# A change to a kernel

A Trainium2 kernel in Tile. Each change is traced through the code before it is run; then its result is given, and at the end why.

## The inputs

From the reference program:

~~~python
D_MODEL = 1024
BATCH = 1
SEQ = 512
DEPTH = 2
CHUNK = 64
Q_BLOCK = 128
MLA_HEADS = 8
Q_LORA = 384
KV_LORA = 256
QK_NOPE = 64
QK_ROPE = 32
V_HEAD = 64
ROPE_THETA = 10000.0
MLSTM_HEADS = 8
MLSTM_HEAD_DIM = 64
MLSTM_W = MLSTM_HEADS * MLSTM_HEAD_DIM
MLSTM_CONV = 4
D_FF = 2816
FFN_CONV = 3
MLA_W = MLA_HEADS * V_HEAD
IN_SIZES = (Q_LORA, KV_LORA, QK_ROPE,
            MLSTM_W, MLSTM_W, MLSTM_W, MLSTM_W,
            MLSTM_HEADS, MLSTM_HEADS,
            D_MODEL, D_MODEL)
IN_COLS = sum(IN_SIZES)
CTX_LEN = 256
GRID_W = 64
N_MIXERS = 2
N_HEADS = 16
N_KV_HEADS = 4
HEAD_DIM = D_MODEL // N_HEADS
KV_GROUP = N_HEADS // N_KV_HEADS
ROPE_PAIRS_PER_AXIS = HEAD_DIM // 4
CONV_WIDTH = 31
CONV_PAD = CONV_WIDTH // 2
D_FF_2 = (((8 * D_MODEL + 2) // 3 + 255) // 256) * 256
N_CONV_LAYERS = (DEPTH + N_MIXERS - 1) // N_MIXERS
N_ATTN_LAYERS = DEPTH // N_MIXERS
N_MOD = 6
EPS = 1e-6
_drawn_inputs = setup_inputs
def setup_inputs(seed=0):
    out = dict(first_inputs(seed))
    for name, value in second_inputs(seed + 1).items():
        if name != "x":
            out[name + "_2"] = value
    return out
def setup_inputs(seed=0):
    import zlib
    import numpy as np
    out = dict(_drawn_inputs(seed))
    spreads = {}
    factors = {'norm_mix_w': 8.0,
     'q_norm_w': 8.0,
     'kv_norm_w': 8.0,
     'mlstm_conv_b': 43.517,
     'mlstm_head_norm_w': 8.0,
     'norm_ffn_w': 5.924,
     'ffn_conv_b': 6.013,
     'final_norm_w': 2.758,
     'conv_b_pw1_2': 27.241,
     'conv_b_dw_2': 8.0,
     'conv_ln_g_2': 13.242,
     'conv_ln_b_2': 64.0,
     'conv_b_pw2_2': 54.486,
     'attn_q_g_2': 8.0,
     'attn_k_g_2': 8.0,
     'b_mod_2': 3.123}
    for name, (base, spread) in spreads.items():
        noise = np.random.default_rng([zlib.crc32(name.encode()), seed]).standard_normal(out[name].shape)
        drawn = base * np.exp(spread * noise) if base else spread * noise
        out[name] = __import__('jax').numpy.asarray(drawn.astype(out[name].dtype))
    for name, factor in factors.items():
        out[name] = (out[name] * factor).astype(out[name].dtype)
    return out
~~~

## The kernel

This version passes the check below. Parts that the changes do not touch are left out, as marked.

~~~python
from contextlib import ExitStack
import numpy as np
import concourse.bass as bass
import concourse.tile as tile
from concourse import mybir
F32 = mybir.dt.float32
F32R = mybir.dt.float32r
I32 = mybir.dt.int32
AF = mybir.ActivationFunctionType
ALU = mybir.AluOpType
AX = mybir.AxisListType
PSUM = bass.MemoryType.PSUM
DRAM = bass.MemoryType.DRAM
D = 1024
T = 512
TC = 256
KD = 8
# ... lines 18 to 21 left out
def _constants():
# ... lines 23 to 38 left out
    ang = np.concatenate([row[:, None] * inv[None, :], col[:, None] * inv[None, :]], axis=1).astype(np.float32)
# ... lines 40 to 42 left out
    lo = (s < 64)[:, None]
# ... lines 44 to 54 left out
class Squares:
# ... lines 56 to 71 left out
    def add(self, sl, src, square=True):
# ... lines 73 to 85 left out
        keys = set(range(sl.start, sl.stop, 256))
# ... lines 87 to 97 left out
        pt = self.net.ps(2 * len(blocks), "nrm", "nm")
# ... lines 99 to 103 left out
class Net:
# ... lines 105 to 114 left out
    def pool(self, stack, name, reuse="tile", **kw):
        return stack.enter_context(self.tc.tile_pool(name=name, bufs=1, reuse_waits=reuse, **kw))
    def open_tags(self, pool, tags):
        self.tag_pool.update({t: (pool, b) for t, b in tags.items()})
    def t(self, tag, name, shape=(128, 512), dt=F32):
        pool, bufs = self.tag_pool[tag]
        return pool.tile(list(shape), dt, name=name, tag=tag, bufs=bufs)
    def st(self, st, tag, name, dt=F32):
        return self.t(tag + st.c, name, (128, st.n), dt)
    def psum(self, **tags):
        self.pstack.close()
# ... lines 126 to 128 left out
    def ps(self, n=512, name="pt", tag="pt"):
        return self.pp.tile([128, n], F32, name=name, tag=tag, bufs=self.pbufs[tag])
    def tiny(self, shape, name, bufs=6, dt=F32):
        return self.tp.tile(list(shape), dt, name=name, tag=name, bufs=bufs)
    def split(self, src, hi, lo):
        nc = self.nc
        nc.scalar.copy(hi, src)
        nc.vector.tensor_tensor(lo, src, hi.bitcast(F32), ALU.subtract)
# ... lines 137 to 143 left out
    def load_x(self, st, k, sl, tag):
        t = self.t(tag, "xr", (128, sl.stop - sl.start))
        self.nc.sync.dma_start(out=t, in_=st.xd[k][:, sl])
        return t
    def spill_x(self, st, name):
        st.xd = [self.spill(t, f"{name}_{k}") for k, t in enumerate(st.x)]
    def wraw(self, src, k0, nk, c0, n, hp=None):
        t = self.wp.tile([128, nk, n], F32, name="wraw", tag="raw", bufs=self.nraw)
        with self.tc.high_priority(offset=self.HP if hp is None else hp):
            self.nc.sync.dma_start(
                out=t, in_=src[k0 * 128:(k0 + nk) * 128, c0:c0 + n].rearrange("(k p) n -> p k n", p=128)
# ... lines 155 to 163 stand in the diff
    def mm3(self, out, quads, first=True, last=True):
        n = len(quads)
        for i, (sh, sl, mh, ml) in enumerate(quads):
            for j, (x, y) in enumerate(((sh, mh), (sh, ml), (sl, mh))):
                self.nc.tensor.matmul(
                    out, lhsT=x, rhs=y,
                    start=first and i == 0 and j == 0, stop=last and i == n - 1 and j == 2,
                )
    def cols(self, src, k0, nk, c0, ncols, key=lambda m: m, raws=(), wide=False):
        units = []
        for i, c in enumerate(range(0, ncols, 256)):
            w = min(256, ncols - c)
            box = list(raws[i:i + 1])
            def raw(c=c, w=w, box=box):
                if not box:
                    box.append(self.wraw(src, k0, nk, c0 + c, w))
                return box[0]
            if wide:
                both = []
                def part(j, raw=raw, w=w, both=both):
                    if not both:
                        both.extend(self.wsplit(raw(), nk, w))
# ... lines 186 to 188 left out
            for j in range(0, w, 128):
                units.append((
                    key((c + j) // 128),
                    lambda raw=raw, j=j: self.wsplit(raw()[:, :, j:j + 128], nk, 128),
                ))
        return units
    def mm(self, unit, act, sl, out, m=128):
        hi, lo = unit
        self.mm3(out, [(hi[:, k, :m], lo[:, k, :m], h[:, sl], l[:, sl]) for k, (h, l) in enumerate(zip(*act))])
    def outs(self, count, acts):
        res = [[] for _ in range(count)]
        for t, act in enumerate(acts):
            n = act[0][0].shape[-1]
            for j in range(count):
                if t == 0:
                    res[j].append(self.ps(n))
                else:
                    if j % 2 == 0:
                        pair = self.ps(n * min(2, count - j), "pq", "pq")
                    res[j].append(pair[:, n * (j % 2):n * (j % 2) + n])
        return res
    def gemm(self, units, acts, ev, parts=None, lead=0, tail=0, group=1, done=None):
# ... lines 211 to 215 left out
        for us, mode in steps:
            us = [(key, load()) for key, load in us]
            if mode == "tail":
                for t, sl in parts:
                    for key, u in us:
                        pt = self.ps(sl.stop - sl.start, "pt")
# ... lines 222 to 239 left out
    def fill(self, n=1):
        while n and self.fillers:
            try:
                next(self.fillers[0])
                n -= 1
            except StopIteration:
                self.fillers.pop(0)
    def finish(self, gen):
        while any(g is gen for g in self.fillers):
# ... lines 249 to 251 left out
        self.kp = self.pool(stack, "const")
# ... lines 253 to 258 left out
        self.psum(pt=6, nm=1)
        self.tag_pool = {}
        self.nraw = 2
        self.nw = 4
# ... lines 263 to 270 left out
    def vectors(self):
# ... lines 272 to 324 left out
            pt = self.ps(128, "vt", "nm")
            nc.tensor.transpose(pt[:, :used], stage[:used], self.ident[:used, :used])
            nc.vector.tensor_copy(vec[:, g * 128:g * 128 + used], pt[:, :used])
        def rest(tag):
            for g in range(1, ng):
                load(g, tag)
                yield
        load(0)
        return rest
    def load_tokens(self, src, st, tag, acc, stage=None):
        nc = self.nc
        st.x = [self.st(st, tag, f"x{k}") for k in range(KD)]
        for tb in range(st.n // 128):
# ... lines 338 to 342 left out
            for q in range(2):
# ... lines 344 to 346 left out
                for j in range(4):
                    dst = st.x[q * 4 + j][:, tb * 128:(tb + 1) * 128]
# ... lines 349 to 364 left out
    def gemv(self, src, bias, outs, sections, tag="gv"):
# ... lines 366 to 390 left out
    def gemv1(self, src, bias, out, sections, tag="gv", width=512):
# ... lines 392 to 415 left out
    def mod_tiles(self, name):
        return [self.kp.tile([128, 8], F32, name=f"{name}{s}") for s in range(6)]
    def start_gemv(self, g):
        self.fillers.append(g)
        return g
# ... lines 421 to 428 left out
        pt = acc.total(sl)
        w = pt.shape[-1]
        r = self.tiny([128, 128], "rsm", bufs=2)[:, :w]
        nc.scalar.activation(r, pt, AF.Sqrt, bias=self.eps, scale=1.0 / width)
# ... lines 433 to 449 left out
    def quad(self, tag, n, name="h"):
        return self.t(tag, name, (128, 4, n), F32R)
# ... lines 452 to 455 left out
    def norm_part(self, st, h, acc, sl, a, b):
# ... lines 457 to 459 left out
        for k in range(KD):
            u = self.t("s" + st.c, "u", (128, w))
            hi, lo = h[0][k][:, sl], h[1][k][:, sl]
# ... lines 463 to 479 left out
    def attn_out(self, yp, sums, dst=None):
        nc = self.nc
        inv = self.tiny([128, 2, 4], "sinv", bufs=2)
        nc.vector.reciprocal(inv, sums)
        rb = self.ps(512, "rb", "b")
        for b in range(4):
            for e in range(2):
                nc.tensor.matmul(
                    rb[64 * e:64 * e + 64, b * 128:(b + 1) * 128], lhsT=inv[:, e, b:b + 1].to_broadcast([128, 64]),
                    rhs=self.ident, start=True, stop=True,
                )
        y = self.t("yt", "y")
        nc.scalar.copy(y, rb)
        nc.vector.tensor_tensor(y, yp, y, ALU.mult)
        hi, lo = dst or (self.t("y", "yh", dt=F32R), self.t("y", "yl", dt=F32R))
        self.split(y, hi, lo)
        return hi, lo
class First(Net):
    def run(self, st, late):
# ... lines 499 to 511 left out
        for k, _ in enumerate(zip(
            self.gemv1(a["ada_w"][0], self.v["ada_b0"], mods[0], (1,), "gs", 1024),
            self.gemv(a["ada_w"][0], self.v["ada_b0"], {0: mods[0]}, (0,), "gs"),
            strict=True,
        )):
# ... lines 517 to 530 left out
        for l in range(2):
# ... lines 532 to 544 left out
            if self.stop == f"ffn{l}":
                if l == 0:
                    mstack.close()
                gstack.close()
                return rstack
        gstack.close()
        self.spill_x(st, "x1")
        self.h0 = h
        return rstack
    def final_normer(self, st):
# ... lines 555 to 558 left out
        def final(sl, acc):
            r = self.rstd(acc, sl, D)
            for k in range(KD):
# ... lines 562 to 566 left out
    def start2(self, st, late):
        rstack, gstack = ExitStack(), ExitStack()
        self.open_tags(self.pool(rstack, "xf", side="right"), dict(x=8, f=8))
        self.open_tags(self.pool(gstack, "gv", side="right"), dict(gvw=3))
        for _ in late("s"):
# ... lines 572 to 578 left out
        gstack.close()
        self.h0 = self.norm(st, acc, *self.mod_cols(0, 0, 0))
        self.spill_x(st, "x1")
        return rstack
    def wide_psum(self):
        for g in self.gen2:
            self.finish(g)
        self.pstack.close()
        self.gstack.close()
        self.psum(pt=4, pq=2, nm=2)
# ... lines 589 to 592 left out
                     for l in range(2)]
    def mod_cols(self, l, j, t):
        m = self.mods2[l][t]
        i = 0 if j == 0 else 3
        return self.scale_cols(m[i + 1], self.norm_g(l, 2 * j), f"acol{t}"), m[i]
    def norm_g(self, l, j):
        return self.v[f"ng{l}"][:, 8 * j:8 * j + 8]
    def pos_tables(self):
        nc, a = self.nc, self.a
        pi = self.kp.tile([128, 4], I32, name="posi")
# ... lines 603 to 610 stand in the diff
        tp = 2 * np.pi
        c1 = 6.28125
        c2 = float(np.round((tp - c1) * 2 ** 20) / 2 ** 20)
        c3 = float(np.float32(tp - c1 - c2))
        nc.vector.tensor_scalar(n, ang, float(1 / tp), magic, ALU.mult, ALU.add)
        nc.vector.tensor_scalar(n, n, magic, None, ALU.subtract)
        for c in (c1, c2, c3):
            nc.vector.scalar_tensor_tensor(ang, n, -c, ang, ALU.mult, ALU.add)
        self.sin = self.kp.tile([128, 4, 16], F32, name="sin")
        self.cos = self.kp.tile([128, 4, 16], F32, name="cos")
        nc.scalar.activation(self.sin, ang, AF.Sin)
        nc.scalar.activation(self.cos, ang, AF.Sin, scale=0.5)
        nc.vector.tensor_tensor(self.cos, self.cos, self.cos, ALU.mult)
        nc.vector.tensor_scalar(self.cos, self.cos, -2.0, 1.0, ALU.mult, ALU.add)
    def rope(self, x, heads, tb=None):
        nc = self.nc
        bs = slice(0, 4) if tb is None else slice(tb, tb + 1)
        nb = bs.stop - bs.start
        x1, x2 = x[:, :, :, 0:16], x[:, :, :, 16:32]
        shp = [128, nb, heads, 16]
        cos = self.cos[:, bs, None, :].to_broadcast(shp)
        sin = self.sin[:, bs, None, :].to_broadcast(shp)
        t = self.tiny([128, 4] + shp[1:], "scr", bufs=2)
        nc.vector.tensor_tensor(t[:, 0], x1, cos, ALU.mult)
        nc.gpsimd.tensor_tensor(t[:, 1], x2, sin, ALU.mult)
        nc.vector.tensor_tensor(t[:, 2], x2, cos, ALU.mult)
        nc.gpsimd.tensor_tensor(t[:, 3], x1, sin, ALU.mult)
        nc.vector.tensor_tensor(x1, t[:, 0], t[:, 1], ALU.subtract)
        nc.vector.tensor_tensor(x2, t[:, 2], t[:, 3], ALU.add)
    def mixer(self, l, st, h, gate, gen, nxt, raws):
        nc, a = self.nc, self.a
        hh, hl = h
# ... lines 643 to 647 left out
        def ev_c(lst, nm, wname, tag):
            def f(m, t, sl, pt):
# ... lines 650 to 655 left out
                hi = self.t(tag, nm + "h", dt=F32R)
                lo = self.t(tag, nm + "l", dt=F32R)
                nc.scalar.activation(hi, pt, AF.Copy, scale=w)
                nc.vector.scalar_tensor_tensor(lo, pt, w, hi.bitcast(F32), ALU.mult, ALU.subtract)
                lst.append((hi, lo))
            return f
        rst = {}
        def rms_tok(nm, width, scale):
# ... lines 664 to 669 left out
            r = self.tiny([128, 8], "r" + nm, bufs=2)
            nc.scalar.activation(r, pt, AF.Sqrt, bias=self.eps, scale=1.0 / width)
# ... lines 672 to 682 left out
        raw = self.wp.tile([128, KD, 96], F32, name="wmisc", tag="raw", bufs=self.nraw)
        with self.tc.high_priority(offset=self.HP):
# ... lines 685 to 698 left out
        pt = self.ps(128, "krp", "nm")
        for tb in range(4):
# ... lines 701 to 704 left out
        pt = self.ps(512, "krp", "nm")
        for tb in range(4):
# ... lines 707 to 709 left out
        for i in range(2):
            kh, kl = self.kT[i]
# ... lines 712 to 715 left out
        for g in range(2):
            raw = self.wraw(w_uq, 0, 3, g * 384, 384)
# ... lines 718 to 721 left out
            for tb in range(4):
                ts = slice(tb * 128, (tb + 1) * 128)
# ... lines 724 to 731 left out
            raw = self.wraw(w_ukv, 0, 2, g * 512, 512)
            u = self.wsplit(raw, 2, 512)
            kv = self.t("kv8", "kvtok", (128, 4, 512))
            for tb in range(4):
                ts = slice(tb * 128, (tb + 1) * 128)
# ... lines 737 to 741 left out
        self.psum(pt=2, a=2, b=2, c=1)
# ... lines 743 to 773 left out
        for cg in range(2):
            raw = self.wraw(w_in, 0, KD, 1696 + cg * 256, 256)
            us = [self.wsplit(raw[:, 0:4], 4, 256), self.wsplit(raw[:, 4:8], 4, 256)]
            for tb in range(4):
                ts = slice(tb * 128, (tb + 1) * 128)
# ... lines 779 to 798 left out
        def ev_bl(m, t, sl, pt):
# ... lines 800 to 805 left out
            hi = self.t("f", "mh", dt=F32R)
            lo = mlo[m // 4][:, m % 4]
# ... lines 808 to 818 left out
    def mla(self, qt, kvt):
        nc = self.nc
        out = []
        def prep(j):
            q, kv, hg = qt[j // 2], kvt[j // 2], 2 * (j % 2)
            qk = []
            for e in range(2):
                h = hg + e
                kh, kl = self.kT[e]
# ... lines 828 to 833 left out
                kp = self.ps(512, "kp", "b")
# ... lines 835 to 839 left out
        def scores(j, pr, qk, sums):
            pts = [[self.t("f", "pth", (128, 2, 256)) for _ in range(pr + 1)] for _ in range(2)]
            for o in range(2):
# ... lines 843 to 845 left out
                for e in range(2):
                    qh, ql, kh, kl = qk[e]
                    sp = self.ps(n, "sp", "a")
# ... lines 849 to 857 left out
                    for i in range(pr + 1):
                        w = min(2, qb + 1 - 2 * i)
                        dst = pts[e][i][:, :w, o * 128:o * 128 + 128]
# ... lines 861 to 866 left out
        def values(j, pr, pts, yp):
            kv, hg = kvt[j // 2], 2 * (j % 2)
# ... lines 869 to 880 left out
        for j in range(4):
            sums = self.tiny([128, 2, 4], "sums", bufs=3)
# ... lines 883 to 890 left out
                        self.yp = self.ps(512, "yp", "c")
# ... lines 892 to 896 left out
    def mlstm(self, l, gates, qk, vx, so):
# ... lines 898 to 903 left out
        nc.scalar.activation(t3, t3, AF.Exp, scale=-1.0)
        nc.scalar.activation(t3, t3, AF.Ln, bias=1.0)
# ... lines 906 to 917 left out
        ws = self.t("qT", "wsr", (8, 4, 128))
# ... lines 919 to 931 left out
        nc.scalar.activation(bf, bf, AF.Exp, scale=-2.0)
        nc.vector.tensor_scalar(mm, mm, -1.0, None, ALU.mult)
        nc.vector.tensor_scalar(ws, ws, 0.125, None, ALU.mult)
        pt = self.ps(64, "gw", "b")
# ... lines 936 to 953 left out
        for c in range(4):
# ... lines 955 to 969 left out
            pr = self.ps(512, "pr", "c")
# ... lines 971 to 999 left out
            if c < 3:
                kt = self.ps(512, "kt", "b")
# ... lines 1002 to 1023 left out
        for j in range(4):
            g = self.reload(so[j], self.t("s", "sor"))
            nc.vector.scalar_tensor_tensor(g, ym[j], self.v[f"hn{l}"][:, j:j + 1], g, ALU.mult, ALU.mult)
            hi = self.t("y", "lh", dt=F32R)
            lo = self.t("y", "ll", dt=F32R)
            self.split(g, hi, lo)
            out.append((hi, lo))
        return out
    def ffn(self, l, st, h, gate, step, between=None):
# ... lines 1033 to 1037 left out
        for g0, gn in ((0, 6), (6, 8), (14, 8)):
            acts, held = [], {}
            def conv(m, pt, name):
                w = lambda j: self.v[f"fcw{l}"][:, 44 * j + m:44 * j + m + 1]
                o = self.t("s", name)
                nc.scalar.activation(o, pt, AF.Identity, scale=w(2), bias=self.v[f"fcb{l}"][:, m:m + 1])
                for j in (1, 0):
                    d = 2 - j
                    nc.vector.scalar_tensor_tensor(o[:, d:], pt[:, :T - d], w(j), o[:, d:], ALU.mult, ALU.add)
                return o
            def ev_up(key, t, sl, pt):
# ... lines 1049 to 1056 left out
                hi = self.t("f", "fh", dt=F32R)
                lo = self.t("y", "fl", dt=F32R)
                self.split(g, hi, lo)
                acts.append((hi, lo))
            ua = self.cols(up, 0, KD, g0 * 128, gn * 128, lambda m: ("a", g0 + m))
            uv = self.cols(up, 0, KD, FF + g0 * 128, gn * 128, lambda m: ("v", g0 + m))
            units = [u for pair in zip(ua, uv) for u in pair]
            self.gemm(units, [h], ev_up, parts, lead=0 if g0 else 4)
            last = g0 + gn == 22
            if between and g0 == 6:
                between()
            if last:
                acc = Squares(self, st)
            def ev_down(m, t, sl, pt):
                x = xs[m][:, sl]
                nc.vector.scalar_tensor_tensor(x, pt, gate[:, m:m + 1], x, ALU.mult, ALU.add)
                if last:
                    acc.add(sl, x)
            self.gemm(
                self.cols(down, g0, gn, 0, D), [([t[0] for t in acts], [t[1] for t in acts])], ev_down, parts,
# ... lines 1077 to 1090 stand in the diff
        self.hc0 = self.norm(self.ctx, acc, *self.mod_cols(0, 0, 1))
        self.spill_x(self.ctx, "cx")
        self.conv_weights()
    def run2(self, st, rstack):
        ctx = self.ctx
        streams = [st, ctx]
        wide = [(0, sl) for sl in st.halves]
        col = lambda l, i, t, j: self.post_col(self.mods2[l][t][i], self.norm_g(l, j), t)
        yc = self.conv_in(ctx, self.hc0, self.GROUPS[0])
        hc = self.layer_norm(ctx, *yc, self.new_h(ctx))
        rstack.close()
        yx = self.conv_in(st, self.h0, self.GROUPS[1])
        xstack, hstack = ExitStack(), ExitStack()
        self.open_tags(self.pool(xstack, "xr", side="right"), dict(xr=6))
        self.open_tags(self.pool(hstack, "ln", side="right"), dict(ln=4))
        hx = self.new_h(st, "ln")
        self.layer_norm(st, *yx, hx)
        hc_, step = self.poster(ctx, col(0, 2, 1, 1), self.mod_cols(0, 1, 1), "xr")
        self.conv_out(ctx, hc, None, step)
        hx_, step = self.poster(st, col(0, 2, 0, 1), self.mod_cols(0, 1, 0), "xr")
        self.conv_out(st, hx, wide, step)
        hstack.close()
        xstack.close()
# ... lines 1114 to 1140 stand in the diff
        for tb in range(st.n // 128):
            ts = slice(tb * 128, (tb + 1) * 128)
            for half in range(2):
                pt = self.ps(512, "xt")
                for j in range(4):
                    self.nc.tensor.transpose(pt[:, j * 128:(j + 1) * 128], st.x[half * 4 + j][:, ts], self.ident)
                t = self.t("s", "xt")
                self.nc.scalar.copy(t, pt)
                self.nc.sync.dma_start(out=d[ts, half * 512:(half + 1) * 512], in_=t)
        return d
    def rows(self, col):
        res = []
        for half in range(2):
            pt = self.ps(512, "cb")
            for j in range(4):
                k = half * 4 + j
                self.nc.tensor.matmul(
                    pt[:, j * 128:(j + 1) * 128], lhsT=col[:, k:k + 1].to_broadcast([128, 128]), rhs=self.ident,
                    start=True, stop=True,
                )
            t = self.t("cb", "cb")
            self.nc.scalar.copy(t, pt)
            res.append(t)
        return res
    def post_col(self, gate, g, t):
        c = self.tiny([128, KD], f"pcol{t}", bufs=2)
        self.nc.vector.tensor_tensor(c, gate, g, ALU.mult)
        return c
    def residual(self, st, ys, acc, col, sl, tag, acc2=None):
        nc = self.nc
        r = self.rstd(acc, sl, D)
        for k in range(KD):
            xr = self.load_x(st, k, sl, tag)
            y = ys[k][:, sl]
            nc.vector.scalar_tensor_tensor(y, y, col[:, k:k + 1], r, ALU.mult, ALU.mult)
            nc.vector.tensor_tensor(y, y, xr, ALU.add)
            if acc2:
                acc2.add(sl, y)
    def poster(self, st, col, mod, tag, htag="h"):
        h = []
        sq = []
        def step(ys, sl, acc):
            if not h:
                h.extend(self.new_h(st, htag))
                sq.append(Squares(self, st, pe=True))
                st.x = ys
            if self.stop in ("conv", "attn"):
                return
            self.residual(st, ys, acc, col, sl, tag + st.c, sq[0])
            self.norm_part(st, h, sq[0], sl, *mod)
        return h, step
    def conv_weights(self):
        nc = self.nc
        wdw = self.a["conv_w_dw_2"][0]
        self.wt = self.kp.tile([128, 32, 8], F32, name="wt")
        pt = self.ps(256, "wtp", "nm")
# ... lines 1197 to 1207 left out
    def conv_in(self, s, h, groups):
# ... lines 1209 to 1212 left out
        stack = ExitStack()
# ... lines 1214 to 1217 left out
        ys, held = [], {}
        sums = Squares(self, s, pe=True)
        def taps(i, u):
# ... lines 1221 to 1242 left out
            bias = self.v["bdw"][:, i:i + 1]
# ... lines 1244 to 1275 left out
        nc.scalar.activation(mean, sums.total(slice(0, s.n)), AF.Copy, scale=1.0 / D)
# ... lines 1277 to 1292 left out
    def conv_out(self, s, h, parts, step):
        ys = [None] * KD
# ... lines 1295 to 1305 left out
        if not parts:
            step(ys, slice(0, s.n), acc)
        return ys
    def gated(self, l, streams, hs, parts, g0, gn, tag):
        nc, a = self.nc, self.a
        acts = [([], []) for _ in streams]
        held, quads = {}, []
        def ev(key, t, sl, pt):
# ... lines 1314 to 1321 left out
            if tag == "h":
                i = len(acts[t][0])
                if i % 4 == 0:
                    quads[:] = [self.quad(tag, s.n) for _ in range(2)]
                hi, lo = (q[:, i % 4] for q in quads)
            else:
                hi = self.st(s, tag, "fh", F32R)
                lo = self.st(s, tag, "fl", F32R)
            self.split(u, hi, lo)
            acts[t][0].append(hi)
            acts[t][1].append(lo)
        ua = self.cols(a["ffn_w1_2"][l], 0, KD, g0 * 128, gn * 128, lambda m: ("a", m))
        uv = self.cols(a["ffn_w3_2"][l], 0, KD, g0 * 128, gn * 128, lambda m: ("v", m))
        self.gemm([u for pair in zip(ua, uv) for u in pair], hs, ev, parts, lead=0 if g0 else 4, group=2)
        return acts
    def token_gemm(self, src, k0, nk, half, acts, blocks, hold, ev):
        units = []
        for r in range(0, nk, 4):
            n = min(4, nk - r)
            box = []
            def raw(r=r, n=n, box=box):
                if not box:
                    box.append(self.wraw(src, (k0 + r), n, half * 512, 512))
                return box[0]
            units += [lambda i=i, raw=raw: self.wsplit(raw()[:, i:i + 2], 2, 512) for i in range(0, n, 2)]
# ... lines 1347 to 1349 left out
        us, pts = {}, {}
        for i, b in steps:
            if i not in us:
                us[i] = units[i]()
            if b not in pts:
                pts[b] = self.ps(512, "pt", "pq" if b[0] else "pt")
            wh, wl = us[i]
            hi, lo = acts[b[0]]
            ts = slice(b[1] * 128, (b[1] + 1) * 128)
            self.mm3(
                pts[b], [(hi[2 * i + e][:, ts], lo[2 * i + e][:, ts], wh[:, e], wl[:, e]) for e in range(2)],
                first=i == 0, last=i == nu - 1,
            )
            if i == nu - 1:
                ev(b, half, pts[b])
    def swiglu(self, l, streams, hs, parts, posts, tag, groups, prepare=None):
        nc = self.nc
# ... lines 1367 to 1373 stand in the diff
            last = g0 + gn == 22
            if prepare and not g0:
                prepare()
            def ev(b, half, pt):
                if not g0:
                    y = ys[b, half] = self.t("y" + streams[b[0]].c, "ty")
                    nc.scalar.copy(y, pt)
                    return
                y = ys[b, half]
                nc.vector.tensor_tensor(y, y, pt, ALU.add)
                if last:
                    posts[b[0]].add(b[1], half, y, y)
            for half in range(2):
                self.token_gemm(self.a["ffn_w2_2"][l], g0, gn, half, acts, blocks, gn // 2 if last and half else 0, ev)
        stack.close()
class Last:
    def __init__(self, net, st, rows, xs=None):
# ... lines 1391 to 1394 left out
        self.ss = net.tiny([128, 2, st.n // 128, 2], "ss" + st.c, bufs=2)
        self.y = {}
    def add(self, tb, half, y, out):
        n = self.n
        nc = n.nc
        sq = n.t("jk", "sq")
        nc.scalar.activation(sq, y, AF.Square, accum_out=self.ss[:, 0, tb, half:half + 1])
        out = self.product(out)
        nc.vector.tensor_tensor(out, y, self.rows[half], ALU.mult)
        self.y[tb, half] = out
        if half:
            self.finish(tb)
    def product(self, out):
        return self.n.t("yc", "yc")
    def rms(self, i, tb):
        n = self.n
        nc = n.nc
        r = n.tiny([128, 1], "rms", bufs=4)
        nc.vector.tensor_tensor(r, self.ss[:, i, tb, 0:1], self.ss[:, i, tb, 1:2], ALU.add)
        nc.scalar.activation(r, r, AF.Sqrt, bias=n.eps, scale=1.0 / D)
        nc.vector.reciprocal(r, r)
        return r
    def finish(self, tb):
        n = self.n
        r = self.rms(0, tb)
        for half in range(2):
            y = self.y[tb, half]
            n.nc.vector.scalar_tensor_tensor(y, y, r, self.x[tb, half], ALU.mult, ALU.add)
            n.nc.sync.dma_start(out=n.out[0, tb * 128:(tb + 1) * 128, half * 512:(half + 1) * 512], in_=y)
class Post(Last):
    def __init__(self, net, st, rows, mod, src, dst=None, htag="h", xtag=None):
# ... lines 1426 to 1428 left out
        self.dst = dst
# ... lines 1430 to 1434 left out
    def finish(self, tb):
# ... lines 1436 to 1438 left out
        ts = slice(tb * 128, (tb + 1) * 128)
        if not self.h:
            self.q = [n.quad(self.htag + self.st.c, self.st.n) for _ in range(4)]
            self.h.extend(n.views(self.q))
        r = self.rms(0, tb)
        for half in range(2):
            cs = slice(half * 512, (half + 1) * 512)
            x = n.t("xr", "xr")
            nc.sync.dma_start(out=x, in_=self.src[ts, cs])
            y = self.y[tb, half]
            o = n.t(self.xtag, "xt") if self.xtag else y
            nc.vector.scalar_tensor_tensor(o, y, r, x, ALU.mult, ALU.add)
            if self.dst is not None:
                nc.sync.dma_start(out=self.dst[ts, cs], in_=o)
            sq = n.t("jk", "sq")
            nc.scalar.activation(sq, o, AF.Square, accum_out=self.ss[:, 1, tb, half:half + 1])
            self.x[tb, half] = o
        r = self.rms(1, tb)
        diag = n.tiny([128, 128], "scr", bufs=2)
        nc.scalar.activation(diag, n.ident, AF.Copy, scale=r)
        for half in range(2):
            pt = n.ps(512, "ht", "nm")
            for j in range(4):
                js = slice(j * 128, (j + 1) * 128)
                nc.tensor.matmul(pt[:, js], lhsT=self.x[tb, half][:, js], rhs=diag, start=True, stop=True)
# ... lines 1464 to 1470 stand in the diff
class Attention:
    def __init__(self, net, st):
        self.n = net
        self.st = st
        nc, a, kp = net.nc, net.a, net.kp
        self.gq = kp.tile([128, 2, 64], F32, name="gqk")
        for i, nm in enumerate(("attn_q_g_2", "attn_k_g_2")):
            nc.sync.dma_start(out=self.gq[:, i], in_=a[nm].to_broadcast([128, 64]))
        self.qtok = [[None] * 4 for _ in range(2)]
        self.ktok = [None] * 6
        self.vtok = [None] * 6
    def tables(self):
# ... lines 1483 to 1486 left out
        self.tab = []
        for i in range(2):
            g = self.gq[:, i].rearrange("p (i e) -> p e i", e=2)
            row = []
            for e, tr, nm in ((0, cos, "c0"), (1, sin, "s1"), (0, sin, "s0"), (1, cos, "c1")):
                t = net.t("tab", f"{nm}{i}", (128, 4, 32))
                nc.gpsimd.tensor_tensor(t, tr, g[:, e, None, :].to_broadcast([128, 4, 32]), ALU.mult)
                row.append(t)
            self.tab.append(row)
    def rope(self, x, dst, tb, i):
        n = self.n
        nc = n.nc
        h = x.shape[-1] // 64
        xe = x.rearrange("p (h i e) -> p e h i", h=h, e=2)
        dv = dst.rearrange("p h d (e i) -> p d e h i", e=2)
        c0, s1, s0, c1 = (t[:, tb, None, :].to_broadcast([128, h, 32]) for t in self.tab[i])
        for o, (u, v, op) in enumerate(((c0, s1, ALU.subtract), (s0, c1, ALU.add))):
            tt = n.t("s", "rt", (128, 2, h, 32))
            nc.gpsimd.tensor_tensor(tt[:, 0], xe[:, 0], u, ALU.mult)
            nc.vector.tensor_tensor(tt[:, 1], xe[:, 1], v, ALU.mult)
            for d in range(dv.shape[1]):
                nc.vector.tensor_tensor(dv[:, d, o], tt[:, 0], tt[:, 1], op)
    def head_rstd(self, pt, heads, r, scale=None):
        n = self.n
        nc = n.nc
        sq = n.t("s", "hsq", (128, heads * 64))
        nc.scalar.activation(sq, pt, AF.Square)
        nc.vector.tensor_reduce(r, sq.rearrange("p (h e) -> p h e", h=heads), AX.X, ALU.add)
        nc.scalar.activation(r, r, AF.Sqrt, bias=n.eps, scale=1.0 / 64)
        nc.vector.reciprocal(r, r)
        if scale is not None:
            nc.vector.tensor_scalar(r, r, scale, None, ALU.mult)
    def kv_weights(self):
        n, a = self.n, self.n.a
        us = []
        for src in (a["attn_wk_2"][0], a["attn_wv_2"][0]):
            raw = n.wraw(src, 0, KD, 0, 256)
            us.append([n.wsplit(raw[:, 0:4], 4, 256), n.wsplit(raw[:, 4:8], 4, 256)])
        return us
    def kv(self, us, hs, s, i0):
        n = self.n
        nc = n.nc
        hh, hl = hs[s]
        for isk in (True, False):
            for i in (i0, i0 + 1):
                tb = i + 4 * s
                ts = slice(i * 128, (i + 1) * 128)
                pt = n.ps(256)
                u = us[0 if isk else 1]
                for kh in range(2):
                    n.mm3(pt, [(hh[kh * 4 + k][:, ts], hl[kh * 4 + k][:, ts], u[kh][0][:, k], u[kh][1][:, k])
                               for k in range(4)], first=kh == 0, last=kh == 1)
                if isk:
                    self.key(tb, pt)
                    continue
                if i % 2 == 0:
                    vt = n.t("vt", "vtok", (128, 2, 256))
                self.vtok[tb] = vt[:, i % 2]
# ... lines 1545 to 1571 stand in the diff
        r = n.tiny([128, 4], "kr")
        self.head_rstd(pt, 4, r)
        kn = n.t("s", "kn", (128, 256))
        nc.vector.tensor_tensor(
            kn.rearrange("p (h e) -> p h e", h=4), pt.rearrange("p (h e) -> p h e", h=4),
            r[:, :, None].to_broadcast([128, 4, 64]), ALU.mult)
        dst = self.ktok[tb] = n.t("kt", "ktok", (128, 4, 2, 64))
        if tb < 4:
            self.rope(kn, dst, tb, 1)
            return
        k4 = kn.rearrange("p (h i e) -> p e h i", h=4, e=2)
        g4 = self.gq[:, 1].rearrange("p (i e) -> p e i", e=2)
        for d in range(2):
            for e in range(2):
                nc.gpsimd.tensor_tensor(
                    dst.rearrange("p h d (e i) -> p d e h i", e=2)[:, d, e], k4[:, e],
                    g4[:, e, None, :].to_broadcast([128, 4, 32]), ALU.mult)
    def keys(self, kv):
        n = self.n
        kk = [n.t("kk", nm, (128, 768), F32R) for nm in ("kkh", "kkl")]
        for o, w in ((0, 4), (4, 2)):
            pt = n.ps(w * 128, "kp", "q")
            for b in range(w):
                n.nc.tensor.transpose(
                    pt[:, b * 128:(b + 1) * 128], self.ktok[o + b][:, kv].rearrange("p d e -> p (d e)"), n.ident)
            ks = slice(o * 128, (o + w) * 128)
            n.split(pt, kk[0][:, ks], kk[1][:, ks])
        return kk
    def queries(self, j):
# ... lines 1601 to 1603 left out
        for tb in range(4):
            h0 = 2 * (j % 4)
            nc.tensor.transpose(
                qp[:, tb * 128:(tb + 1) * 128],
                self.qtok[j // 4][tb][:, h0:h0 + 2].rearrange("p h d e -> p (h d e)"), n.ident)
        qqs = []
        for e in range(2):
            r, o = slice(64 * e, 64 * e + 64), slice(64 - 64 * e, 128 - 64 * e)
            qq = n.t("qq", "qq", dt=F32R)
            nc.scalar.copy(qq[r], qp[r])
            nc.vector.tensor_tensor(qq[o], qp[r], qq[r].bitcast(F32), ALU.subtract)
            qqs.append(qq)
        return qqs
    def run(self, hs, cstack):
# ... lines 1618 to 1643 stand in the diff
            return kk, self.queries(j)
        def scores(pr, kk, qqs, sums):
            pts = [n.t("pth", "pth", (128, 6, 256)) for _ in range(2)]
            for o in range(2):
                qb = 2 * pr + o
                qs = slice(qb * 128, qb * 128 + 128)
                for e in range(2):
                    sp = n.ps(768, "sp", "sp")
                    for k0, kn in ((0, 512), (512, 256)):
                        for i, km in enumerate(kk):
                            nc.tensor.matmul(sp[:, k0:k0 + kn], lhsT=qqs[e][:, qs], rhs=km[:, k0:k0 + kn], start=i == 0, stop=i == 1)
                    mx = n.tiny([128, 1], "mx")
                    nc.vector.tensor_reduce(mx, sp, AX.X, ALU.max, negate=True)
                    p = n.t("pa", "pa", (128, 768))
                    nc.scalar.activation(p, sp, AF.Exp, bias=mx, accum_out=sums[:, e, qb:qb + 1])
                    for b0, bn in ((0, 4), (4, 2)):
# ... lines 1660 to 1663 left out
                        dst = pts[e][:, b0:b0 + bn, o * 128:o * 128 + 128]
                        if b0 == 0:
                            nc.scalar.copy(dst, tv)
                        else:
                            nc.vector.tensor_copy(dst, tv)
            return pts
        def values(j, pr, pts, yp):
            kv = j // 2
            for kb in range(6):
                for e in range(2):
                    nc.tensor.matmul(yp[64 * e:64 * e + 64, pr * 256:pr * 256 + 256], lhsT=self.vtok[kb][:, kv * 64:kv * 64 + 64],
                                     rhs=pts[e][:, kb], start=kb == 0, stop=kb == 5)
        ys = []
        kk, qqs = prep(0, kk)
        ready = None
        for j in range(8):
            sums = n.tiny([128, 2, 4], "sums", bufs=3)
            cur = kk, qqs
            for pr in range(2):
# ... lines 1683 to 1690 stand in the diff
                    if pr == 0:
# ... lines 1692 to 1700 stand in the diff
        stack.close()
    def out(self, post):
        n = self.n
        ys = self.ys
        def ev(b, half, pt):
            post.add(b[1], half, pt, n.t("y", "yo"))
        for half in range(2):
            n.token_gemm(
                n.a["attn_wo_2"][0], 0, KD, half, [([y[0] for y in ys], [y[1] for y in ys])],
                [(0, tb) for tb in range(4)], 2 * half, ev)
def build(tc, a, out, stop=None):
    with ExitStack() as stack:
        net = Second(tc, a, out, stop)
        net.setup(stack)
        net.open_tags(net.pool(stack, "base"), dict(h=4, y=8, s=4, acc=1))
        late = net.vectors()
        x = Stream(T, "")
# ... lines 1718 to 1723 left out
        if stop:
            for k in range(KD):
                tc.nc.sync.dma_start(out=out[k], in_=x.x[k])
        left.close()
_INS = [
# ... lines 1729 to 1732 left out
    "conv_ln_b_2", "conv_w_pw2_2", "conv_b_pw2_2", "attn_wq_2", "attn_wk_2", "attn_wv_2", "attn_wo_2", "attn_q_g_2",
    "attn_k_g_2", "ffn_w1_2", "ffn_w3_2", "ffn_w2_2",
]
def kernel(**inputs):
# ... lines 1737 to 1745 left out
    out = nc.dram_tensor("out_0_dram", (1, T, D), F32, kind="ExternalOutput").ap()
# ... lines 1747 to 1750 left out
~~~

## The check

Each version is built for the chip and then run in the instruction-level simulator with its race detector on. The run must end, and the outputs must be finite and agree with the reference within bounds. A version can fail by a data race, a semaphore race, a deadlock, NaN or inf, wrong values, a read of memory that it has not written, or a refusal by the build. The simulator fills memory that was never written with NaN and refuses most reads of bytes that still belong to an earlier tile. Tile gives a tile its slot at its first write; tiles of one tag take their slots in the order in which the code first writes them, while other ready work may be reordered; a deadlock over slots is found when the kernel is built.

## Change 1, to the kernel above

~~~diff
--- before.py
+++ after.py
@@ -155,9 +155,10 @@
             )
         return t
     def wsplit(self, raw, nk, n, pool=None, hp=None):
+        nw = 2 if pool else self.nw
         pool = pool or self.wp
-        hi = pool.tile([128, nk, n], F32R, name="whi", tag="whi", bufs=self.nw)
-        lo = pool.tile([128, nk, n], F32R, name="wlo", tag="wlo", bufs=self.nw)
+        hi = pool.tile([128, nk, n], F32R, name="whi", tag="whi", bufs=nw)
+        lo = pool.tile([128, nk, n], F32R, name="wlo", tag="wlo", bufs=nw)
         with self.tc.high_priority(offset=self.HP if hp is None else hp):
             self.split(raw, hi, lo)
         return hi, lo
@@ -603,8 +604,8 @@
         nc.scalar.dma_start(out=pi, in_=a["positions"].rearrange("o (b p) -> p (o b)", p=128))
         pf = self.kp.tile([128, 4], F32, name="posf")
         nc.vector.tensor_copy(pf, pi)
-        ang = self.kp.tile([128, 4, 16], F32, name="ang")
-        n = self.kp.tile([128, 4, 16], F32, name="angn")
+        ang = self.t("s", "ang", (128, 4, 16))
+        n = self.t("s", "angn", (128, 4, 16))
         for b in range(4):
             nc.vector.tensor_scalar(ang[:, b], self.k["inv"], pf[:, b:b + 1], None, ALU.mult)
         magic = float(1.5 * 2 ** 23)
@@ -1077,14 +1078,18 @@
                 tail=4 if last else 0, done=lambda t, sl: step(sl, acc),
             )
 class Second(First):
+    LOW = 1
+    QHP = 60
+    QF = 2
+    QS = 2
+    ACTLOW = (0, 1)
     GROUPS = ((6, 6, 5, 4, 4, 4, 3, 3), (4, 4, 4, 5, 5, 5, 5, 6))
     def open_ctx(self):
         self.cstack = ExitStack()
         self.open_tags(self.pool(self.cstack, "c"), dict(hc=4))
         self.ystack = self.cstack.enter_context(ExitStack())
-        self.open_tags(self.pool(self.ystack, "cy"), dict(sc=4))
         self.zstack = self.ystack.enter_context(ExitStack())
-        self.open_tags(self.pool(self.zstack, "cz"), dict(yc=8, accc=1, xrc=4))
+        self.open_tags(self.pool(self.zstack, "cz"), dict(yc=8, accc=1, xrc=4, sc=4))
         self.ctx = Stream(TC, "c")
         acc = Squares(self, self.ctx)
         self.load_tokens(self.a["ctx_2"][0], self.ctx, "y", acc)
@@ -1114,27 +1119,27 @@
         if self.stop == "conv":
             self.cstack.close()
             return ExitStack()
-        xstack = ExitStack()
-        self.open_tags(self.pool(xstack, "xr", side="right"), dict(xr=4, low=1, jk=1))
         posts = []
         def prepare():
             x01 = [self.spill_tokens(s, f"x01{s.c}") for s in streams]
             self.zstack.close()
-            self.open_tags(self.pool(self.ystack, "tk"), dict(yc=4, cb=4))
+            self.open_tags(self.pool(self.ystack, "tk"), dict(yc=4, cb=4, xr=4, low=self.LOW, jk=1))
             for t, s in enumerate(streams):
                 dst = None if t else self.dp.tile([T, D], F32, name="x02")
                 posts.append(Post(self, s, self.rows(col(0, 5, t, 3)), self.mod_cols(1, 0, t), x01[t], dst))
         self.swiglu(
             0, streams, [hx_, hc_], [(1, slice(0, TC))] + wide, posts, "a", ((0, 6), (6, 6), (12, 6), (18, 4)), prepare)
-        xstack.close()
         at = Attention(self, st)
         at.run([q.h for q in posts], self.cstack)
         xstack = ExitStack()
-        self.open_tags(self.pool(xstack, "end", side="right"), dict(xr=4, low=2, jk=1, h2=4, tx=8, cb=4, yc=5))
+        self.open_tags(self.pool(xstack, "end", side="right"), dict(xr=4, low=2, jk=1, h2=4, tx=8, cb=4))
         post = Post(self, st, self.rows(col(1, 2, 0, 1)), self.mod_cols(1, 1, 0), posts[0].dst, None, "h2", "tx")
         end = Last(self, st, self.rows(col(1, 5, 0, 3)), post.x)
         at.out(post)
+        self.cstack.close()
+        self.open_tags(self.pool(self.cstack, "yc"), dict(yc=4))
         self.swiglu(1, [st], [post.h], wide, [end], "h", ((0, 4), (4, 6), (10, 6), (16, 6)))
+        self.cstack.close()
         return xstack
     def spill_tokens(self, st, name):
         d = self.dp.tile([st.n, D], F32, name=name)
@@ -1367,7 +1372,7 @@
         ys = {}
         stack = ExitStack()
         if tag == "a":
-            self.open_tags(self.pool(stack, "fa", side="right"), dict(a=12, ac=12))
+            self.open_tags(self.pool(stack, "fa", side="right"), dict(a=12, ac=12, sc=4))
         blocks = [(t, tb) for t, s in enumerate(streams) for tb in range(s.n // 128)]
         for g0, gn in groups:
             acts = self.gated(l, streams, hs, parts, g0, gn, tag)
@@ -1464,7 +1469,11 @@
             low = n.t("low", "low", (128, 4, 128))
             for j in range(4):
                 k = half * 4 + j
-                nc.scalar.activation(low[:, j], pt[:, j * 128:(j + 1) * 128], AF.Identity, scale=a[:, k:k + 1], bias=b[:, k:k + 1])
+                pj = pt[:, j * 128:(j + 1) * 128]
+                if half in n.ACTLOW:
+                    nc.scalar.activation(low[:, j], pj, AF.Identity, scale=a[:, k:k + 1], bias=b[:, k:k + 1])
+                else:
+                    nc.vector.tensor_scalar(low[:, j], pj, a[:, k:k + 1], b[:, k:k + 1], ALU.mult, ALU.add)
             hi, lo = (q[:, :, ts] for q in self.q[2 * half:2 * half + 2])
             nc.scalar.copy(hi, low)
             nc.vector.tensor_tensor(lo, low, hi.bitcast(F32), ALU.subtract)
@@ -1545,27 +1554,26 @@
                 nc.scalar.copy(self.vtok[tb], pt)
     def q_weights(self, cg, pool=None, hp=None):
         n = self.n
-        us = []
-        for r4 in range(2):
-            raw = n.wraw(n.a["attn_wq_2"][0], r4 * 4, 4, cg * 512, 512)
-            us += [n.wsplit(raw[:, 0:2], 2, 512, pool, hp), n.wsplit(raw[:, 2:4], 2, 512, pool, hp)]
-        return us
+        raw = n.wraw(n.a["attn_wq_2"][0], 0, KD, cg * 256, 256)
+        return [n.wsplit(raw[:, 4 * i:4 * i + 4], 4, 256, pool, hp) for i in range(2)]
     def query(self, us, hs, cg, tb, tag="pt"):
         n = self.n
         hh, hl = hs[0]
         ts = slice(tb * 128, (tb + 1) * 128)
-        pt = n.ps(512, "pt", tag)
-        for kq in range(4):
-            n.mm3(pt, [(hh[kq * 2 + k][:, ts], hl[kq * 2 + k][:, ts], us[kq][0][:, k], us[kq][1][:, k])
-                       for k in range(2)], first=kq == 0, last=kq == 3)
-        r = n.tiny([128, 8], "qr")
-        self.head_rstd(pt, 8, r, 0.125)
-        qn = n.t("s", "qn")
+        pt = n.ps(256, "pt", tag)
+        for kh in range(2):
+            n.mm3(pt, [(hh[kh * 4 + k][:, ts], hl[kh * 4 + k][:, ts], us[kh][0][:, k], us[kh][1][:, k])
+                       for k in range(4)], first=kh == 0, last=kh == 1)
+        r = n.tiny([128, 4], "qr")
+        self.head_rstd(pt, 4, r, 0.125)
+        qn = n.t("s", "qn", (128, 256))
         n.nc.vector.tensor_tensor(
-            qn.rearrange("p (h e) -> p h e", h=8), pt.rearrange("p (h e) -> p h e", h=8),
-            r[:, :, None].to_broadcast([128, 8, 64]), ALU.mult)
-        q = self.qtok[cg][tb] = n.t("y", "qtok", (128, 8, 1, 64))
-        self.rope(qn, q, tb, 0)
+            qn.rearrange("p (h e) -> p h e", h=4), pt.rearrange("p (h e) -> p h e", h=4),
+            r[:, :, None].to_broadcast([128, 4, 64]), ALU.mult)
+        if cg % 2 == 0:
+            self.qtok[cg // 2][tb] = n.t("y", "qtok", (128, 8, 1, 64))
+        h0 = 4 * (cg % 2)
+        self.rope(qn, self.qtok[cg // 2][tb][:, h0:h0 + 4], tb, 0)
     def key(self, tb, pt):
         n = self.n
         nc = n.nc
@@ -1618,26 +1626,30 @@
         n = self.n
         nc, a = n.nc, n.a
         stack = ExitStack()
-        n.open_tags(n.pool(stack, "kvp", side="right"), dict(kt=6, vt=3, tab=8, kk=4))
+        n.open_tags(n.pool(stack, "kvp", side="right"), dict(kt=6, vt=3, tab=8))
         self.tables()
         wstack = ExitStack()
         ws = self.kv_weights()
-        n.ystack.close()
-        qw = self.q_weights(0, n.pool(wstack, "qw", side="right"), 60)
-        self.kv(ws, hs, 0, 0)
-        for tb in range(2):
-            self.query(qw, hs, 0, tb)
-        self.kv(ws, hs, 0, 2)
+        qw = self.q_weights(0, n.pool(wstack, "qw", side="right"), n.QHP)
+        for i in (0, 2):
+            self.kv(ws, hs, 0, i)
+            for tb in (i, i + 1):
+                self.query(qw, hs, 0, tb)
         self.kv(ws, hs, 1, 0)
         n.psum(sp=2, b=2, q=1, c=1)
-        for tb in range(2, 4):
-            self.query(qw, hs, 0, tb, "b")
-        kk = self.keys(0)
         wstack.close()
         cstack.close()
-        n.open_tags(n.pool(stack, "at", side="right"), dict(pth=4, pa=3, qq=4, yt=1))
-        qw = self.q_weights(1)
-        self.query(qw, hs, 1, 0, "b")
+        n.open_tags(n.pool(cstack, "ye"), dict(ye=4))
+        n.open_tags(n.pool(stack, "at", side="right"), dict(pth=4, pa=3, qq=4, yt=1, kk=4))
+        def rest():
+            for cg in range(1, 4):
+                us = self.q_weights(cg)
+                for tb in range(4):
+                    self.query(us, hs, cg, tb, "q")
+                    yield
+        kk = self.keys(0)
+        g = n.start_gemv(rest())
+        n.fill(n.QF)
         def prep(j, kk):
             if j % 2 == 0 and j:
                 kk = self.keys(j // 2)
@@ -1683,8 +1695,7 @@
                 pts = scores(pr, *cur, sums)
                 if pr == 0 and j < 7:
                     kk, qqs = prep(j + 1, kk)
-                if 0 < 2 * j + pr < 4:
-                    self.query(qw, hs, 1, 2 * j + pr, "q")
+                n.fill(n.QS)
                 if ready:
                     ready()
                 def ready(j=j, pr=pr, pts=pts, sums=sums):
@@ -1692,9 +1703,13 @@
                         self.yp = n.ps(512, "yp", "c")
                     values(j, pr, pts, self.yp)
                     if pr:
-                        if j % 4 == 0:
-                            self.yq = [n.quad("h", T) for _ in range(2)]
-                        ys.append(n.attn_out(self.yp, sums, [q[:, j % 4] for q in self.yq]))
+                        if j < 2:
+                            dst = [n.t("ye", "ye", dt=F32R) for _ in range(2)]
+                        else:
+                            if j % 2 == 0:
+                                self.yq = n.quad("h", T)
+                            dst = [self.yq[:, 2 * (j % 2) + i] for i in range(2)]
+                        ys.append(n.attn_out(self.yp, sums, dst))
         ready()
         n.psum(pt=6, nm=2)
         self.ys = ys
~~~

### Trace

1. Hunks in order.
 - `wsplit`: two buffers per tag in a passed pool, `self.nw` otherwise.
 - `pos_tables`: `ang` and `angn` leave `kp` for tag "s".
 - `Second`: new constants; `sc=4` moves from "cy" to "cz".
 - `run2`: the right-hand "xr" pool disappears, and xr, low and jk join "tk". "end" loses yc; a new "yc" pool with 4 slots opens on `cstack`.
 - `swiglu`: "fa" gains `sc=4`.
 - `Post.finish`: optional vector path for `low`.
 - `q_weights`, `query`: four 256-column groups replace two of 512.
 - `Attention.run`: `ystack.close()` is gone, tk lives until `cstack.close()`, pool "ye" is added, kk moves to "at", queries become a filler generator, and the destinations of `attn_out` change.

2. `wsplit`. `q_weights(0, pool)` makes two splits of [128,4,256], which is 2 whi and 2 wlo, and `nw=2` gives exactly two of each. Both pairs are held until the last cg 0 query, with no third request. Later `q_weights(cg)` goes to `wp` with `self.nw`, initially 4. The four pairs of `kv_weights` are last read in `kv(ws, hs, 1, 0)`, traced before `rest()` starts, so those slots can be released.

3. `pos_tables`. Tag "s" has four slots of 2 KiB, and the two tiles are 256 B each. Each is written before it is read: `ang[:, b]` for b 0..3, then `n` from `ang`. Holding two of four blocks nobody. The call site is left out; it must follow `open_tags(... s=4 ...)` in `build`. That line runs right after `setup`, and the printed lines show no earlier call.

4. Does any user of "sc" find a closed pool? Context norms and conv use "cz". `swiglu` with tag "a" opens "fa" first, so `tag_pool["sc"]` points there before `gated` runs and before `prepare` closes `zstack`. "fa" lives to the end of `swiglu`. Attention's printed code asks only for "s". This closes.

5. xr, low, jk in "tk". `prepare` opens them before the `Post` objects are built, and `finish` first requests them in the last group. `tk` is closed by `cstack.close()` through the nested `ystack`, after both posts are done. Pool order on the left is c, then tk; on the right kvp, then qw, with `wstack.close()` before "at" opens. Nesting holds.

6. Space, in KiB per partition.
 - Old swiglu 0: c 16 + cy 4 + tk 16 + xr 12 + fa 36 = 84. New: 16 + 28 + 40 = 84.
 - Old attention start: c 16 + kvp 34 + qw 32 = 82. New: 16 + tk 28 + kvp 22 + qw 16 = 82.
 - Old main loop: kvp 34 + at 43 = 77. New: kvp 22 + at (24+9+8+2+12 = 55) + ye 8 = 85.
 
 So 85 is 1 KiB over the known 84, less 512 B saved in `kp`. The other standing pools cannot all be formed from the printed lines: h 32, y 16, s 8, raw 16 and whi/wlo 32 make 104, plus 85 is 189 of about 208 KiB as the Trainium skill's SBUF page gives it, before constants, acc and tiny tiles. No overflow is shown.

7. Shapes in `query`. `pt` is 256 columns. `us[kh][0][:, k]` is [128,256] with k 0..3, and `hh[kh*4+k]` covers 0..7. `first` is kh 0 and `last` is kh 1, so one start and one stop per tile. `head_rstd(pt, 4, r, 0.125)` matches r [128,4]. `rope` gets h = 4; `dst` is [128,4,1,64], `dv[:, 0, o]` is [128,4,32], and tt[:,0] is the same. The GpSimd product reads `qn` and the tables, all SBUF, so no PSUM operand reaches GpSimd.

8. Are queries written before `queries(j)` transposes them? cg covers heads 4cg to 4cg+3. Twelve yields: two at `n.fill(n.QF)` (cg 1, tb 0,1), then two per trip. (0,0): cg 1 tb 2,3. (0,1) and (1,0): cg 2. (1,1) and (2,0): cg 3. The reads: prep(1) at (0,0) needs cg 0; prep(2) at (1,0) needs cg 1, complete at (0,0); prep(4) at (3,0) needs cg 2, complete at (1,0); prep(6) at (5,0) needs cg 3, complete at (2,0). If an earlier filler were left in the list the count would slip; `wide_psum` finishes `gen2`, and no other remaining one is printed. Every read follows its write.

9. Slots of qtok. cg 0 and cg 2 take four "y" tiles each, eight in all, equal to `y=8`. `attn_out` receives `dst`, so it asks for none. The "yo" tiles come after the last `queries`. PSUM: sp is 3 KiB, two banks, times two, plus b 2, q 1, c 1 is eight. Tag "q" with one buffer passes from query to keys in order, and each is evacuated before the next needs it.

10. Could `quad("h", T)` overwrite or wait on `hs[0]`, whose four quads fill `h=4`? j 0 and 1 write "ye", four tiles for four slots. `ready` for (2,1) runs in trip (3,0), while the last reading query, cg 3 tb 3, is traced in (2,0). So the first quad waits only on earlier work. j 2, 4, 6 take one quad each, three in total, with indices 2*(j%2)+i giving 0..3. All are written before `at.out` reads them.

11. "ye" is read by `at.out`, then `self.cstack.close()` follows. Does `post.add` need yc meanwhile? `Post.product` is among left-out lines. In the passing code ctx holds all four yc slots as `ty`, and a product in yc would have to read one while waiting for it, so the override must return `out`.

12. yc with 4 slots for `Last`. Half 0 writes tb 0..3 and fills all four. At half 1, tb 0, the product needs a fifth. Slot (0,0) frees after `finish(0)` multiplies it and stores it. Does that need the fifth tile? `rms` reads only `ss`, filled by the Square activation, and the constant `n.eps`; the half 0 `scalar_tensor_tensor` reads (0,0), r and `self.x[0,0]`; the DMA follows. None depends on the blocked product, and ready work may be reordered past it while first writes keep their order. The store frees a slot, then (0,1) is written. For tb 3 the same chain holds. So this is a stall and not a cycle.

13. `ACTLOW = (0, 1)` sends both halves down the old activation, so the vector branch never runs.

14. Weighing. No certain fault was found. The riskiest new access is the fifth yc tile, closed by `r = self.rms(0, tb)` depending only on `ss` and `n.eps`; next is the reuse of "h", closed by `if j < 2:`. Residual risks are the unsummed space in the attention loop (H) and a slot cycle (D). The forecast is that the version passes.

Verdict before the run: it passes the check (chance of passing: 77 in 100).

### Result

The version passed the check.

## Why change 1 passed

A near version deadlocked:

~~~text
DeadlockException: Deadlock detected!
Tile h_24354 (needed by I-24370, InstTensorCopy from kernel.py::135) is waiting for a slot of tag 'h' (without tag= or offset=, a tile's tag is its name) of pool 'base' (bufs=4); all of that tag's slots are held by h_22787, h_22788, h_22789, h_22790.
Tile yp_24788 (needed by I-24789, InstMatmult from kernel.py::1681) is waiting for a slot of tag 'c' of pool 'ps6' (bufs=1); all of that tag's slots are held by yp_24493.
Tile y_24662 (needed by I-24663, InstTensorCopy from kernel.py::493) is waiting for a slot of tag 'yt' of pool 'at' (bufs=1); all of that tag's slots are held by y_24367.
[cut]
~~~

From that version to this one (the hunks that bear on the fault; 2 others are left out):

~~~diff
--- before.py
+++ after.py
@@ -1082,4 +1082,5 @@
     QHP = 60
     QF = 2
+    QS = 2
     ACTLOW = (0, 1)
     GROUPS = ((6, 6, 5, 4, 4, 4, 3, 3), (4, 4, 4, 5, 5, 5, 5, 6))
@@ -1636,4 +1640,5 @@
         wstack.close()
         cstack.close()
+        n.open_tags(n.pool(cstack, "ye"), dict(ye=4))
         n.open_tags(n.pool(stack, "at", side="right"), dict(pth=4, pa=3, qq=4, yt=1, kk=4))
         def rest():
@@ -1691,6 +1696,5 @@
                 if pr == 0 and j < 7:
                     kk, qqs = prep(j + 1, kk)
-                if 2 * j + pr < 12:
-                    n.fill()
+                n.fill(n.QS)
                 if ready:
                     ready()
@@ -1700,7 +1704,11 @@
                     values(j, pr, pts, self.yp)
                     if pr:
-                        if j % 4 == 0:
-                            self.yq = [n.quad("h", T) for _ in range(2)]
-                        ys.append(n.attn_out(self.yp, sums, [q[:, j % 4] for q in self.yq]))
+                        if j < 2:
+                            dst = [n.t("ye", "ye", dt=F32R) for _ in range(2)]
+                        else:
+                            if j % 2 == 0:
+                                self.yq = n.quad("h", T)
+                            dst = [self.yq[:, 2 * (j % 2) + i] for i in range(2)]
+                        ys.append(n.attn_out(self.yp, sums, dst))
         ready()
         n.psum(pt=6, nm=2)
~~~

The weakest place is the reuse of tag `h`. `h=4` slots hold the four quads of `hs[0]`, which every `query` reads until cg 3, tb 3. An attention output that asks for `h` earlier must wait for queries that the code writes later.

The near version did that. `if j % 4 == 0` took two quads when `ready` for (0,1) ran, in trip (1,0). One `n.fill()` per trip after two at the start puts the last query in trip (4,1). Its message fits: `h_24354`, needed by the copy in `split`, waits while `h_22787` to `h_22790` hold all four slots, by the code those of `hs[0]`. `y_24367` keeps `yt`, and `yp_24493` keeps `c`, so later heads stop. How the remaining queries were then held up is not printed; likely through the single-slot tags and the score tiles behind them.

Here `n.fill(n.QS)` with 2 ends the queries in trip (2,0). `if j < 2:` sends j 0 and 1 to `ye`, four tiles in four slots. The first `h` quad is asked for by `ready` of (2,1), in trip (3,0), after the last reader. The rule, from the code and the message: a slot is released only after its tile's last access, so when no other slot of the tag can come free, that access must not depend on the new tile or on work held up behind it.

On a chip. No chip run of this version is shown, and a pass in the simulator leaves that open.

The trace in hindsight. Step 10 decided it: `ye` takes four tiles, the last query stands in (2,0), the first new quad in (3,0), and three quads are taken in all. Step 14 ranks the fifth `yc` tile above it; the near version's run shows `h` to be the sharper risk.

Step 5 is false in "`finish` first requests them": `jk` is already requested in `add`, by `sq = n.t("jk", "sq")`; the pool is open by then all the same.

Step 11's "the override must return `out`" is an inference about left-out lines, drawn from the passing code's slot counts; step 3 on the call site and step 6 on the pools also touch lines not shown. The pass settles for the checker the space doubt, the `yc` chain of step 12 and the place where `ang` is allocated.

To carry over. When work is turned into a filler spread over a loop, find the trip that holds its last read of each tile, and check that no tile of the same tag is first written in an earlier trip unless free slots remain or that read does not depend on the new tile or on work held up behind it.
